# A change to a kernel

A Trainium2 kernel in raw Bass. Each change is traced through the code before it is run; then its result is given, and at the end why.

## The inputs

From the reference program:

~~~python
D_MODEL = 1024
BATCH = 1
SEQ = 256
DEPTH = 2
GRID_W = 64
CTX_LEN = 256
N_MIXERS = 4
Q_BLOCK = 128
ROPE_BASE = 10000.0
EPS = 1e-6
NEG_INF = -1e30
GQA_HEADS = 16
GQA_KV_HEADS = 4
GQA_HEAD_DIM = 64
MLA_HEADS = 16
MLA_NOPE_DIM = 64
MLA_ROPE_DIM = 32
MLA_V_DIM = 64
MLA_Q_LORA = 384
MLA_KV_LORA = 256
DIFF_HEADS = 8
DIFF_HEAD_DIM = 64
NA_HEADS = 16
NA_HEAD_DIM = 64
NA_ROWS = 8
NA_COLS = 16
NA_QROWS = Q_BLOCK // GRID_W
FFN_DIM = 2816
N_EVEN = (DEPTH + 1) // 2
N_ODD = DEPTH // 2
MIX_WIDTH = 1024
A_GROUPS = 4
A_GROUP_DIM = 128
A_WIDTH = A_GROUPS * A_GROUP_DIM
CHUNK = 128
SGU_LN_EPS = 1e-5
B_HEADS = 8
B_HEAD_DIM = 64
B_WIDTH = B_HEADS * B_HEAD_DIM
DECAY_LORA = 64
ICLR_LORA = 64
GATE_LORA = 128
B_IN = 3 * B_WIDTH + DECAY_LORA + ICLR_LORA + GATE_LORA
RWKV_GN_EPS = 64e-5
IN0 = 2 * A_WIDTH + B_IN
C_HEADS = 8
C_KV_HEADS = 2
C_GROUP = C_HEADS // C_KV_HEADS
C_HEAD_DIM = 64
C_WIDTH = C_HEADS * C_HEAD_DIM
KV_WIDTH = C_KV_HEADS * C_HEAD_DIM
N_BRANCH = 3
def setup_inputs(seed=0):
    out = dict(first_inputs(seed))
    for name, value in second_inputs(seed + 1).items():
        if name != "x":
            out[name + "_2"] = value
    return out
def setup_inputs(seed=0):
    import zlib
    import numpy as np
    out = dict(_drawn_inputs(seed))
    spreads = {}
    factors = {'norm1_g': 5.851,
     'gqa_q_norm_g': 8.0,
     'gqa_k_norm_g': 8.0,
     'mla_q_norm_g': 8.0,
     'mla_kv_norm_g': 8.0,
     'rwkv_w2_2': 4.327,
     'nsa_cmp_pos_k_2': 19.951,
     'moe_router_b_2': 3.997,
     'sgu_ln_b_2': 7.167,
     'rwkv_gn_b_2': 2.767}
    for name, (base, spread) in spreads.items():
        noise = np.random.default_rng([zlib.crc32(name.encode()), seed]).standard_normal(out[name].shape)
        drawn = base * np.exp(spread * noise) if base else spread * noise
        out[name] = jnp.asarray(drawn.astype(out[name].dtype))
    for name, factor in factors.items():
        out[name] = (out[name] * factor).astype(out[name].dtype)
    return out
~~~

## The kernel

This version passes the check below. Parts that the changes do not touch are left out, as marked.

~~~python
import math
from contextlib import ExitStack
import numpy as np
import concourse.bass as bass
from concourse import mybir
F32 = mybir.dt.float32
ALU = mybir.AluOpType
ACT = mybir.ActivationFunctionType
AX = mybir.AxisListType.X
SLOT = 2048
RING = 8
NCH = 22
C0W = 384
CRW = 1536
class Tok:
    def __init__(self, q, i):
        self.q, self.i = q, i
class Queue:
    def __init__(self, name):
        self.name, self.ops, self.marked, self.sem = name, [], set(), None
    def op(self, fn, w=()):
        w = [t for t in w if t is not None]
        for t in w:
            if isinstance(t, Tok):
                t.q.marked.add(t.i)
        self.ops.append((fn, w))
        return Tok(self, len(self.ops) - 1)
    def count(self):
        n, self.value = 0, []
        for i in range(len(self.ops)):
            n += i in self.marked
            self.value.append(n)
    def last(self):
        return Tok(self, len(self.ops) - 1) if self.ops else None
class DmaTok:
    def __init__(self, sem):
        self.sem, self.value = sem, 16
class Piece:
    def __init__(self, ap, chunk):
        self.ap, self.chunk = ap, chunk
class Chunk:
    def __init__(self, n, slot):
        self.n, self.slot, self.last = n, slot, None
class Bank:
    def __init__(self, i, ap):
        self.i, self.ap, self.free, self.busy = i, ap, [], False
def consts():
# ... lines 48 to 52 left out
    def perm(pairs, n=128):
        m = np.zeros((128, 128), np.float32)
        for dst, src, s in pairs:
            m[src, dst] = s
        return m
    def axial(half_n, rot):
        t = np.arange(256)
        row, col = (t // 64).astype(np.float32), (t % 64).astype(np.float32)
        half = rot // 2
        inv = (np.float32(10000.0) ** (-np.arange(0, half, 2, dtype=np.float32) / np.float32(half))).astype(np.float32)
        ar, ac = row[:, None] * inv, col[:, None] * inv
        ang = np.concatenate([ar, ar, ac, ac], -1).astype(np.float32)
        return np.cos(ang).T.astype(np.float32), np.sin(ang).T.astype(np.float32)
    def axial_pairs(base, rot):
        q = rot // 4
        out = []
        for i in range(q):
            out += [(base + i, base + q + i, -1.0), (base + q + i, base + i, 1.0),
                    (base + 2 * q + i, base + 3 * q + i, -1.0), (base + 3 * q + i, base + 2 * q + i, 1.0)]
        return out
# ... lines 73 to 96 left out
    nsa[:, 0:128] = perm(pairs)
    pos = np.arange(256, dtype=np.float32)
    inv = (np.float32(500000.0) ** (-np.arange(0, 16, 2, dtype=np.float32) / np.float32(16))).astype(np.float32)
    ang = (pos[:, None] * inv[None, :]).astype(np.float32)
    cc, ss = np.cos(ang).T, np.sin(ang).T
    for base in (0, 64):
        nsa[base:base + 64, 128:384] = 1.0
        nsa[base:base + 8, 128:384] = cc
        nsa[base + 8:base + 16, 128:384] = cc
        nsa[base:base + 8, 384:640] = ss
        nsa[base + 8:base + 16, 384:640] = ss
    neg = np.where(b > a, np.float32(-1e30), np.float32(0))
    nsa[:, 640:768] = neg
    nsa[:, 896:1024] = neg
    for t in range(2):
        ok = (np.arange(15)[None, :] * 16 + 31) <= (t * 128 + p)[:, None]
        nsa[:, 1024 + 15 * t:1039 + 15 * t] = np.where(ok, 0, np.float32(-1e30))
        nsa[:, 1056 + 15 * t:1071 + 15 * t] = ok
    moe = np.zeros((128, CRW), np.float32)
    for e in range(8):
        moe[e, 128 * e:128 * e + 128] = 1.0
        moe[:, 1024 + e] = 8 - e
    return {"c0": c0, "gqa": gqa, "mla": mla, "rw": rw, "nsa": nsa, "moe": moe}
class Prog:
    def __init__(self, nc, consts_shape):
        self.nc = nc
        self.q = {n: Queue(n) for n in ("pe", "act", "dve", "pool", "sp")}
        self.pieces, self.chunks, self.fill = [], [], SLOT
        self.vecs, self.vcol = [], 0
        self.dsems, self.inputs = [], []
        self.ctx = ExitStack()
    def sb(self, name, shape):
        return self.ctx.enter_context(self.nc.sbuf_tensor(name, shape, F32))
    def pe(self, fn, w=()):
        return self.q["pe"].op(fn, w)
    def mm(self, out, lhsT, rhs, start, stop, w=(), tr=False):
        used, w = [], list(w)
        for x in (lhsT, rhs):
            if isinstance(x, Piece):
                used.append(x.chunk)
                w.append(x.chunk)
        l = lhsT.ap if isinstance(lhsT, Piece) else lhsT
        r = rhs.ap if isinstance(rhs, Piece) else rhs
        t = self.pe(lambda e: e.matmul(out, l, r, start=start, stop=stop), w)
        for c in used:
            c.last = t
        return t
    def transpose(self, out, in_, ident, w=()):
        if not isinstance(in_, Piece):
            return self.pe(lambda e: e.transpose(out, in_, ident), w)
        in_.chunk.last = self.pe(lambda e: e.transpose(out, in_.ap, ident), list(w) + [in_.chunk])
        return in_.chunk.last
    def act(self, out, in_, func, w=(), **kw):
        return self.q["act"].op(lambda e: e.activation(out, in_, func, **kw), w)
    def stt(self, out, in0, s, in1, op0, op1, w=(), q="dve"):
        return self.q[q].op(lambda e: e.scalar_tensor_tensor(out=out, in0=in0, scalar=s, in1=in1, op0=op0, op1=op1), w)
    def tt(self, out, in0, in1, op, w=(), q="dve"):
        return self.q[q].op(lambda e: e.tensor_tensor(out, in0, in1, op), w)
    def ts(self, out, in0, s1, s2, op0, op1=None, w=(), q="dve"):
        if op1 is None:
            return self.q[q].op(lambda e: e.tensor_scalar(out, in0, s1, None, op0), w)
        return self.q[q].op(lambda e: e.tensor_scalar(out, in0, s1, s2, op0, op1), w)
    def cp(self, out, in_, w=(), q="dve"):
        if q == "act":
            return self.act(out, in_, ACT.Copy, w)
        return self.q[q].op(lambda e: e.tensor_copy(out, in_), w)
    def recip(self, out, in_, w=()):
        return self.q["dve"].op(lambda e: e.reciprocal(out, in_), w)
    def rmax(self, out, in_, w=(), negate=None):
        return self.q["dve"].op(lambda e: e.tensor_reduce(out, in_, AX, ALU.max, negate=negate), w)
    def rsum(self, out, in_, w=()):
        return self.q["dve"].op(lambda e: e.tensor_reduce(out, in_, AX, ALU.add), w)
    def memset(self, out, v, w=(), q="pool"):
        return self.q[q].op(lambda e: e.memset(out, v), w)
    def dma(self, out, in_, w=(), q="act"):
        t = DmaTok(len(self.dsems))
        self.dsems.append(None)
        self.q[q].op(lambda e: e.dma_start(out, in_).then_inc(self.dsems[t.sem], 16), w)
        return t
    def piece(self, fills, width, rows=128):
        if self.fill + width > SLOT:
# ... lines 178 to 182 left out
            self.q["sp"].op(lambda e: e.dma_start(self.ring[:, c.slot * SLOT:(c.slot + 1) * SLOT],
                                                  self.W[c.n, :, :]).then_inc(self.wsem[c.slot], 16), [old])
        c = self.chunks[-1]
        base = c.slot * SLOT + self.fill
        self.pieces.append((c.n, self.fill, fills))
        self.fill += width
        return Piece(self.ring[0:rows, base:base + width], c)
    def wt(self, name, idx, k, c0, cn=128):
        return self.piece([(name, idx, k * 128, 128, c0, cn, 0, 0)], cn)
    def vec(self, name, idx, n=1, rep=None):
        key = (name, idx, n, rep)
        for k, c in self.vecs:
            if k == key:
                return c
        c = self.vcol
        self.vecs.append((key, c))
        self.vcol += n
        return c
    def V(self, col, j=0):
        return self.VEC[:, col + j:col + j + 1]
    def bank(self, which="ring"):
        r = self.rings[which]
        b = self.banks[r[0]]
        r.append(r.pop(0))
        assert not b.busy, "bank still held"
        b.busy = True
        return b
    def free(self, b, *toks):
        b.busy, b.free = False, list(toks)
    def barrier(self):
        ts = [q.last() for n, q in self.q.items() if n in ("pe", "act", "dve", "pool")]
        self.bar = [t for t in ts if t]
        for n in ("pe", "act", "dve", "pool"):
            self.q[n].op(None, self.bar)
        return self.bar
    def emit(self):
        nc = self.nc
        for c in self.chunks[:-RING]:
            self.q["pe"].marked.add(c.last.i)
        for q in self.q.values():
            q.count()
            q.sem = self.ctx.enter_context(nc.semaphore(f"s_{q.name}"))
        self.wsem = [self.ctx.enter_context(nc.semaphore(f"s_w{i}")) for i in range(RING)]
        self.dsems = [self.ctx.enter_context(nc.semaphore(f"s_d{i}")) for i in range(len(self.dsems))]
        block = self.ctx.enter_context(nc.Block())
        def run(eng, names):
            for name in names:
                q, seen = self.q[name], {}
                for i, (fn, w) in enumerate(q.ops):
                    for t in w:
                        if isinstance(t, Chunk):
                            if name == "sp":
                                if t.last is None:
                                    continue
                                eng.wait_ge(self.wsem[t.slot], 16 * (t.n // RING + 1))
                                key, sem, v = "pe", self.q["pe"].sem, self.q["pe"].value[t.last.i]
                            else:
                                key, sem, v = ("w", t.slot), self.wsem[t.slot], 16 * (t.n // RING + 1)
                        elif isinstance(t, DmaTok):
                            key, sem, v = ("d", t.sem), self.dsems[t.sem], 16
                        else:
                            key, sem, v = t.q.name, t.q.sem, t.q.value[t.i]
                        if seen.get(key, 0) < v:
                            eng.wait_ge(sem, v)
                            seen[key] = v
                    if fn is not None:
                        ins = fn(eng)
                        if i in q.marked:
                            ins.then_inc(q.sem, 1)
                    elif i in q.marked:
                        eng.sem_inc(q.sem, 1)
        @block.sync
        def _(e):
            run(e, ["sp"])
        @block.scalar
        def _(e):
            run(e, ["act"])
        @block.vector
        def _(e):
            run(e, ["dve"])
        @block.gpsimd
        def _(e):
            run(e, ["pool"])
        @block.tensor
        def _(e):
            run(e, ["pe"])
def pipeline(n, stages):
    for i in range(n + len(stages) - 1):
        for s, f in enumerate(stages):
            if 0 <= i - s < n:
                f(i - s)
def build(nc, stop_after=None):
    P = Prog(nc, None)
    x = P.sb("x", [128, 8, 512])
    h = P.sb("h", [128, 8, 512])
    R1 = P.sb("R1", [128, 12288])
    R2 = P.sb("R2", [128, 12288])
    CR = P.sb("CR", [128, CRW])
    C0 = P.sb("C0", [128, C0W])
    P.VEC = P.sb("VEC", [128, 704])
    MOD = P.sb("MOD", [128, 2, 96])
    GS = P.sb("GS", [128, 2, 16])
    SC = P.sb("SC", [128, 16])
    RS = P.sb("RS", [128, 512])
    SM = P.sb("SM", [128, 320])
    P.ring = P.sb("ring", [128, RING * SLOT])
    P.banks = [Bank(i, P.ctx.enter_context(nc.psum_tensor(f"ps{i}", [128, 512], F32))) for i in range(8)]
    P.rings = {"ring": list(range(8))}
    ident, ones, blk = C0[:, 0:128], C0[:, 128:256], C0[:, 256:384]
    SQ = R2[:, 11264:12288].rearrange("p (a n) -> p a n", a=2)
    mm, pe, act, stt, tt, ts, cp, V = P.mm, P.pe, P.act, P.stt, P.tt, P.ts, P.cp, P.V
    dC = P.dma(C0[:, :], nc_in(P, "const_c0", (128, C0W)))
    P.VECD = True
    dX = P.dma(x[:, :, :], nc_in(P, "xt", (128, 8, 512)))
    cc_in = nc_in(P, "cc", (128, 16))
    dS = P.dma(SC[:, :], cc_in)
    dV = DmaTok(len(P.dsems))
    P.dsems.append(None)
    P.q["act"].op(lambda e: e.dma_start(P.VEC[:, 0:P.vcol], P.VECdram).then_inc(P.dsems[dV.sem], 16))
    tS = act(SC[:, :], SC[:, :], ACT.Silu, [dS])
    eps = P.vec("#1e-6", None)
    zero = P.vec("#0", None)
    state = {"sq": [None, None], "crdma": None}
    def load_consts(name, w):
        state["cr"] = P.dma(CR[:, 0:w], nc_in(P, "const_" + name, (128, CRW))[:, 0:w])
        return state["cr"]
    def ada(layer, parts):
        toks = []
        adab = P.vec("ada_b", (layer,), 48)
        for m in parts:
            b = P.bank()
            for j in range(8):
                for k in range(8):
                    t = mm(b.ap[:, 2 * j:2 * j + 2], P.wt("ada_w", (layer,), k, m * 1024 + j * 128),
                           SC[:, 2 * k:2 * k + 2], k == 0, k == 7, b.free + [tS])
            o = MOD[:, layer, 16 * m:16 * m + 16].rearrange("p (j s) -> p j s", s=2)
            bias = P.VEC[:, adab + 8 * m:adab + 8 * m + 8].rearrange("p (j o) -> p j o", o=1).broadcast_to([128, 8, 2])
            t = tt(o, b.ap[:, 0:16].rearrange("p (j s) -> p j s", s=2), bias, ALU.add, [t, dV])
            P.free(b, t)
            if m in (1, 4):
# ... lines 323 to 337 left out
        tr = act(RS[:, 0:N], RS[:, 0:N], ACT.Exp, [t], scale=-0.5)
# ... lines 339 to 349 left out
    def mod_norm(layer, which, t0, N, w):
        sh = 0 if which == 0 else 3
        both = N == 512
        def col(base, k, s):
            return 2 * k + (1 if both and s == 0 else 0)
        return norm(lambda k: x[:, k, t0:t0 + N], lambda k: h[:, k, t0:t0 + N], 8, N, 1024, w,
                    lambda k, s: GS[:, which, col(0, k, s):col(0, k, s) + 1],
                    segs=SEG2 if both else [(0, 256)],
                    shift=lambda k, s: MOD[:, layer, 16 * sh + col(0, k, s):16 * sh + col(0, k, s) + 1])
    def gate_cols(layer, m, j, both):
        b = 16 * m + 2 * j
        if both:
            return [(0, 256, MOD[:, layer, b + 1:b + 2]), (256, 256, MOD[:, layer, b:b + 1])]
        return [(256, 256, MOD[:, layer, b:b + 1])]
# ... lines 364 to 376 left out
    def conv_ffn(layer, t0, N, w):
        S = N // 256
        cw = [P.vec("ffn_conv_w", (layer, i), 44) for i in range(3)]
        cb = P.vec("ffn_conv_b", (layer,), 44)
        hid = R1[:, 0:22 * N].rearrange("p (j n) -> p j n", n=N)
        U = R2[:, 0:4 * N].rearrange("p (a n) -> p a n", n=N)
# ... lines 383 to 421 left out
    def attention(heads, nk, q_ap, k_ap, v_ap, scale, PB, PT, out, w, extra=None):
# ... lines 423 to 427 left out
        st = [dict() for _ in range(heads)]
        mx = SM[:, 0:32].rearrange("p (a n) -> p a n", n=8)
        def scores(hd):
# ... lines 431 to 460 left out
            for i in range(nq):
                t2 = ts(pb[:, spans[i]:spans[i] + 128 * nk[i]], pb[:, spans[i]:spans[i] + 128 * nk[i]],
                        sm[:, 4 + i:5 + i], None, ALU.mult, w=[t])
                s["norm"].append(t2)
        def turn(hd):
            s = st[hd]
            pb, pt = PB[:, hd % 2, :], PT[:, hd % 2, :]
            banks = [P.bank() for _ in range(nT)]
            tl = {}
            for kt, (q0, at) in enumerate(pts):
                b = banks[at // 512]
                for i in range(q0, nq):
                    o = at % 512 + 128 * (i - q0)
                    src = pb[:, spans[i] + 128 * kt:spans[i] + 128 * kt + 128]
                    t = P.transpose(b.ap[:, o:o + 128], src, ident, b.free + [s["norm"][-1], dC])
                    tl[at // 512] = (t, o + 128)
            s["tr"] = t
            s["pt"] = []
            pv_free = st[hd - 2]["pv"] if hd >= 2 else None
            for i, b in enumerate(banks):
                t, wd = tl[i]
                t = cp(pt[:, 512 * i:512 * i + wd], b.ap[:, 0:wd], [t, pv_free], q="act" if i % 2 else "dve")
                P.free(b, t)
                s["pt"].append(t)
        def values(hd):
            s = st[hd]
            if hd % 2 == 0:
                s["O"] = P.bank()
            else:
                s["O"] = st[hd - 1]["O"]
            b, half = s["O"], (hd % 2) * 64
            for kt, (q0, at) in enumerate(pts):
                t = mm(b.ap[half:half + 64, 128 * q0:128 * nq], v_ap(hd, kt),
                       PT[:, hd % 2, at:at + 128 * (nq - q0)], kt == 0, kt == len(pts) - 1,
                       b.free + s["pt"])
            s["pv"] = t
            if hd % 2:
                t = cp(out(hd // 2), b.ap[:, 0:128 * nq], [t] + list(w), q="act")
                P.free(b, t)
                s["out"] = t
        pipeline(heads, [scores, turn, values])
        return [st[heads - 1]["out"]]
    def qk_tile(N, psrc, gcol, dst, perm, cos, sin, ropes, scratch, w):
        pass
    crd = load_consts("gqa", 640)
    mod_toks = ada(0, [0, 1])
    th = mod_norm(0, 0, 0, 512, [dX] + mod_toks)
    Q = R1[:, 0:4096].rearrange("p (j n) -> p j n", n=512)
    KD = R1[:, 4096:6144].rearrange("p (j n) -> p j n", n=512)
    KT = R1[:, 6144:7168].rearrange("p (j n) -> p j n", n=512)
    TMP = R1[:, 7168:9216].rearrange("p (j n) -> p j n", n=512)
    VT = R2[:, 0:1024].rearrange("p (j n) -> p j n", n=256)
# ... lines 513 to 515 left out
    def q_proj(m):
        s = qs[m]
        s["b"] = b = P.bank()
        for k in range(8):
            t = mm(b.ap[:, :], P.wt("gqa_w_in", (0,), k, m * 128), h[:, k, :], k == 0, k == 7, b.free + th)
        s["t"] = t
        s["sq"] = act(TMP[:, m % 2, :], b.ap[:, :], ACT.Square, [t, qs[m - 2]["ss"] if m >= 2 else None])
    def q_norm(m):
        s = qs[m]
        b2 = P.bank()
        s["ss"] = mm(b2.ap[:, :], blk, TMP[:, m % 2, :], True, True, b2.free + [s["sq"]])
        r = TMP[:, 2 + m % 2, :]
        t = act(r, b2.ap[:, :], ACT.Ln, [s["ss"], qs[m - 2]["fin"] if m >= 2 else None], scale=1.0 / 64, bias=V(eps))
        P.free(b2, t)
        t = act(r, r, ACT.Exp, [t], scale=-0.5)
        s["dst"] = Q[:, m, :] if m < 8 else KT[:, m - 8, :]
        s["n"] = stt(s["dst"], s["b"].ap[:, :], V(gq if m < 8 else gk), r, ALU.mult, ALU.mult, [t])
        P.free(s["b"], s["n"])
    def q_rope(m):
        s = qs[m]
        b = P.bank()
        d = s["dst"][:, 256:512]
        t = mm(b.ap[:, 0:256], perm, d, True, True, b.free + [s["n"], crd])
        t1 = tt(TMP[:, 2 + m % 2, 0:256], b.ap[:, 0:256], sin, ALU.mult, [t])
        P.free(b, t1)
        t2 = tt(d, d, cos, ALU.mult, [t1], q="pool")
        s["fin"] = tt(d, d, TMP[:, 2 + m % 2, 0:256], ALU.add, [t1, t2])
# ... lines 543 to 545 left out
        for half in range(2):
# ... lines 547 to 554 left out
    PB = R2[:, 1024:4096].rearrange("p (a n) -> p a n", a=2)
    PT = R2[:, 4096:7168].rearrange("p (a n) -> p a n", a=2)
    ada_rest = []
    def b64(hd):
        return 64 * (hd % 2)
# ... lines 560 to 565 left out
    tr = project_residual("gqa_w_out", (0,), lambda k: h[:, k, :], 8, 512, 0,
                          lambda j: gate_cols(0, 2, j, True), ta + am)
    P.barrier()
    th = mod_norm(0, 1, 0, 512, tr + am)
    tr = conv_ffn(0, 0, 512, th)
# ... lines 571 to 573 left out
    crd = load_consts("mla", 640)
    am = ada(1, [0, 1, 2])
    th = mod_norm(1, 0, 0, 512, tr + am)
    K = R1[:, 0:8192].rearrange("p (j n) -> p j n", n=512)
    Q = R1[:, 8192:12288].rearrange("p (j n) -> p j n", n=256)
    VT = R2[:, 0:4096].rearrange("p (j n) -> p j n", n=1024)
    CQ = R2[:, 8192:8960].rearrange("p (j n) -> p j n", n=256)
    CK = R2[:, 8960:9984].rearrange("p (j n) -> p j n", n=512)
    KR = R2[:, 9984:10496]
# ... lines 583 to 606 left out
    def rope96(d, j, w):
        b = P.bank()
        t = mm(b.ap[0:96, 0:256], perm, d, True, True, b.free + w + [crd])
        t1 = tt(T2[0:96, j % 2, :], b.ap[0:96, 0:256], sin, ALU.mult, [t, t2free[j % 2]])
        P.free(b, t1)
        t2 = tt(d, d, cos, ALU.mult, [t1], q="pool")
        t2free[j % 2] = tt(d, d, T2[0:96, j % 2, :], ALU.add, [t1, t2])
        return t2free[j % 2]
# ... lines 615 to 618 left out
    def q_up(hd):
        s = hs[hd]
        b = P.bank()
        for k in range(3):
            t = mm(b.ap[0:96, 0:256], P.wt("mla_w_uq", (0,), k, 96 * hd, 96), CQ[:, k, :], k == 0, k == 2, b.free + tq)
        s["q"] = cp(Q[0:96, hd, :], b.ap[0:96, 0:256], [t], q="act")
        P.free(b, s["q"])
    def q_rot(hd):
        hs[hd]["q"] = rope96(Q[0:96, hd, :], hd, [hs[hd]["q"]])
# ... lines 628 to 636 left out
    for half in range(2):
# ... lines 638 to 645 left out
    PB = R2[:, 4096:6144].rearrange("p (a n) -> p a n", a=2)
    PT = R2[:, 6144:8192].rearrange("p (a n) -> p a n", a=2)
# ... lines 648 to 653 left out
    tr = project_residual("mla_w_out", (0,), lambda k: h[:, k, 256:512], 8, 256, 256,
                          lambda j: gate_cols(1, 2, j, False), ta + am)
    P.barrier()
    th = mod_norm(1, 1, 256, 256, tr + am)
    tr = conv_ffn(1, 256, 256, th)
    P.barrier()
    X = lambda k: x[:, k, 256:512]
    H = lambda k: h[:, k, 256:512]
    def plain_norm(name, idx, w):
        g = P.vec(name, idx, 8)
        return norm(X, H, 8, 256, 1024, w, lambda k, s: V(g, k))
    tr = plain_norm("final_norm_g", None, tr)
# ... lines 666 to 672 left out
def nc_in(P, name, shape):
    a = P.nc.dram_tensor(name, shape, F32, kind="ExternalInput").ap()
    P.inputs.append(name)
    return a
def finish(P, x):
    nc = P.nc
    out = nc.dram_tensor("out", (128, 8, 512), F32, kind="ExternalOutput").ap()
    P.barrier()
    t = P.dma(out, x[:, :, :])
    P.q["act"].op(None, [t])
    P.W = nc_in(P, "W", (len(P.chunks), 128, SLOT))
    P.VECdram = nc_in(P, "vec", (128, P.vcol))
    P.emit()
    return P
def second(P, L, stop_after):
    nc = P.nc
    x, h, R1, R2, CR, C0, SM, SQ = (L[n] for n in ("x", "h", "R1", "R2", "CR", "C0", "SM", "SQ"))
    ident, ones, blk, eps, state = (L[n] for n in ("ident", "ones", "blk", "eps", "state"))
    load_consts, plain_norm, project_residual, X, H = (
        L[n] for n in ("load_consts", "plain_norm", "project_residual", "X", "H"))
    mm, act, stt, tt, ts, cp, V = P.mm, P.act, P.stt, P.tt, P.ts, P.cp, P.V
    def bc(ap, shape):
        return ap.broadcast_to(shape)
    def r3(ap, n):
        return ap.rearrange("p (a n) -> p a n", n=n)
    def col3(ap, n):
        return ap.rearrange("p (a o) -> p a o", o=1).broadcast_to([ap.shape[0], ap.shape[1], n])
    def row3(ap, a):
        n = ap.shape[1]
        return ap.rearrange("p (o n) -> p o n", o=1).broadcast_to([ap.shape[0], a, n])
    def swiglu(wg, wu, wd, idx, tiles, scale=None):
        hid = r3(R1[:, 0:tiles * 256], 256)
        sg = r3(R2[:, 0:512], 256)
        last = state.setdefault("sg", [None, None])
        out = []
        for j in range(tiles):
            bs = []
            for name in (wg, wu):
                b = P.bank()
                for k in range(8):
                    t = mm(b.ap[:, 0:256], P.wt(name, idx, k, j * 128), H(k), k == 0, k == 7,
                           b.free + state["hw"])
                bs.append((b, t))
            t = act(sg[:, j % 2, :], bs[0][0].ap[:, 0:256], ACT.Silu, [bs[0][1], last[j % 2]])
            P.free(bs[0][0], t)
            if scale is not None:
                t = tt(sg[:, j % 2, :], sg[:, j % 2, :], scale, ALU.mult, [t], q="pool")
            t = tt(hid[:, j, :], bs[1][0].ap[:, 0:256], sg[:, j % 2, :], ALU.mult,
                   [t, bs[1][1]] + state.get("hidfree", []))
            last[j % 2] = t
            P.free(bs[1][0], t)
            out.append(t)
        t = project_residual(wd, idx, lambda k: hid[:, k, :], tiles, 256, 256, None, [out[-1]])
        state["hidfree"] = [P.q["pe"].last()]
        return t
    crd = load_consts("rw", 1280)
    rows = nc_in(P, "sgu_rows", (3, 512))
    LG, LB = x[:, 0:4, 128:256], x[:, 4:8, 128:256]
    BS, WM = h[:, 4:8, 0:128], h[:, 4:8, 128:256]
    dr = [P.dma(d, rows[i:i + 1, :].broadcast_to([128, 512]).rearrange("p (a n) -> p a n", n=128))
          for i, d in enumerate((LG, LB, BS))]
    th = plain_norm("e_norm_mix_2", (0,), [])
    YA = lambda g: h[:, g, 0:256]
# ... lines 736 to 742 left out
    VN = [x[:, 4 * t:4 * t + 4, 0:128] for t in range(2)]
# ... lines 744 to 783 left out
    LL = R1[:, 3584:4616].rearrange("p (f c n) -> p f c n", f=4, c=2)
    KK, AA, G, KAP, RHO, KH, BH = (r3(R1[:, 4616 + 1024 * i:5640 + 1024 * i], 256) for i in range(7))
# ... lines 786 to 788 left out
    TH, SG = R2[:, 4096:4352], R2[:, 4352:4608]
    EX = [R2[:, 5120 + 256 * i:5376 + 256 * i] for i in range(4)]
# ... lines 791 to 805 left out
    R, KP, VV = (lambda f: PBm[:, f, :]), (lambda f: PBm[:, 4 + f, :]), (lambda f: PBm[:, 8 + f, :])
# ... lines 807 to 811 left out
    CE = -math.exp(-0.5)
# ... lines 813 to 834 left out
        tG = cp(G[:, f, :], b.ap[:, 0:256], [t])
# ... lines 836 to 851 left out
    MID = SM[:, 96:104].rearrange("p (f c) -> p f c", c=2)
    NMID = SM[:, 104:112].rearrange("p (f c) -> p f c", c=2)
    EC = SM[:, 112:116]
# ... lines 855 to 874 left out
    VT = r3(R2[:, 0:1024], 512)
# ... lines 876 to 883 left out
    MB, MZ, MX, MQ, MM, MAK, MRK, MRB = (r3(R2[:, 2048 + 1024 * i:3072 + 1024 * i], 128) for i in range(8))
    WT, NU = R2[:, 10240:10752], R2[:, 10752:11264]
# ... lines 886 to 888 left out
    Y = KK
# ... lines 890 to 914 left out
        tX = []
# ... lines 916 to 1014 left out
    tr = project_residual("e_w_out_2", (0,), lambda k: h[:, k, 0:256], 8, 256, 256, None, [ty, tya])
# ... lines 1016 to 1019 left out
    tr = swiglu("ffn_w_gate_2", "ffn_w_up_2", "ffn_w_down_2", (0,), 22)
# ... lines 1021 to 1023 left out
    crd = load_consts("nsa", 1088)
    th = plain_norm("o_norm_mix_2", (0,), tr)
    QN, QR = r3(R1[:, 0:1024], 256), r3(R1[:, 1024:2048], 256)
    KS, KW = r3(R1[:, 2048:2560], 256), r3(R1[:, 2560:3072], 256)
    KC, VC, KST, KWT = (R1[:, 3072 + 256 * i:3328 + 256 * i] for i in range(4))
    VS = [r3(R1[:, 4096 + 256 * i:4352 + 256 * i], 128) for i in range(2)]
    BG, CG, HD = (r3(R1[:, 4608 + 1024 * i:5632 + 1024 * i], 256) for i in range(3))
    ZC = r3(R1[:, 7680:7680 + 4 * 258], 258)
    Z2 = [R1[:, 8720 + 512 * i:9232 + 512 * i].rearrange("p (g n) -> p g n", g=2) for i in range(2)]
    ZP = [R1[:, 9744 + 480 * i:10224 + 480 * i] for i in range(2)]
    HC = [R1[:, 10704 + 60 * i:10764 + 60 * i] for i in range(2)]
    KCM = R1[:, 10824:10854]
    VCM = R1[:, 10856:10984]
    TP = [R1[:, 10984 + 256 * i:11240 + 256 * i] for i in range(2)]
    GL = SM[:, 120:168]
    def proj(c0, dst, func=None):
        b = P.bank()
        for k in range(8):
            t = mm(b.ap[:, 0:256], P.wt("o_w_in_2", (0,), k, c0), H(k), k == 0, k == 7, b.free + th)
        t = cp(dst, b.ap[:, 0:256], [t], q="act")
        P.free(b, t)
        return t
    def proj_tok(c0, n, dst, func):
        w = [P.wt("o_w_in_2", (0,), k, c0, n) for k in range(8)]
        for c in range(2):
            b = P.bank()
            for k in range(8):
                t = mm(b.ap[:, 0:n], H(k)[:, 128 * c:128 * c + 128], w[k], k == 0, k == 7, b.free + th)
            t = act(dst(c), b.ap[:, 0:n], func, [t])
            P.free(b, t)
        return t
    tfree = [None, None]
    def rope(src, dst, i, w):
        b = P.bank()
        t = mm(b.ap[:, 0:256], CR[:, 0:128], src, True, True, b.free + [w, crd])
        t = tt(TP[i % 2], b.ap[:, 0:256], CR[:, 384:640], ALU.mult, [t, tfree[i % 2]])
        P.free(b, t)
        t2 = tt(dst, src, CR[:, 128:384], ALU.mult, [w, t, crd])
        tfree[i % 2] = tt(dst, dst, TP[i % 2], ALU.add, [t, t2])
        return tfree[i % 2]
# ... lines 1064 to 1073 left out
        for half in range(2):
# ... lines 1075 to 1079 left out
    pos = [P.vec("nsa_cmp_pos_k_2", (0,), 16), P.vec("nsa_cmp_pos_v_2", (0,), 16)]
# ... lines 1081 to 1090 left out
        bs = [P.bank() for _ in range(2)]
# ... lines 1092 to 1126 left out
    STT = SM[:, 168:168 + 96].rearrange("p (a n) -> p a n", a=2)
    st = [dict() for _ in range(8)]
    spans = [(0, 128), (128, 256)]
    ready = [tqr, tkd, tvs, tgl, tcm, tcm2, tq[3]]
    def scores(hd):
# ... lines 1132 to 1179 left out
        s["fin"] = t
    def turn(hd):
        s = st[hd]
        pb, pt = PBb[:, hd % 2, :], PTb[:, hd % 2, :]
        pf = [st[hd - 2]["pv"]] if hd >= 2 else []
        s["pt"] = []
        for br in range(2):
            b = P.bank()
            for at, src in ((0, 0), (128, 128), (256, 256)):
                t = P.transpose(b.ap[:, at:at + 128], pb[:, 384 * br + src:384 * br + src + 128], ident,
                                b.free + [s["fin"]])
            t = cp(pt[:, 384 * br:384 * br + 384], b.ap[:, 0:384], [t] + pf, q="act" if br else "dve")
            P.free(b, t)
            s["pt"].append(t)
        b = P.bank()
        for i in range(2):
            t = P.transpose(b.ap[0:15, 128 * i:128 * i + 128], pb[:, 768 + 15 * i:783 + 15 * i], ident,
                            b.free + [s["fin"]])
        s["tr"] = t
        t = cp(pt[0:15, 768:1024], b.ap[0:15, 0:256], [t] + pf, q="act")
        P.free(b, t)
        s["pt"].append(t)
    def values(hd):
        s = st[hd]
        g, f, o = hd // 4, hd // 2, 64 * (hd % 2)
        s["O"] = b = P.bank() if hd % 2 == 0 else st[hd - 1]["O"]
        pt = PTb[:, hd % 2, :]
        out = b.ap[o:o + 64, :]
        mm(out[:, 0:256], VCM[0:15, 64 * g:64 * g + 64], pt[0:15, 768:1024], True, False, b.free + s["pt"])
        for br in range(2):
            v = VS[1 - br]
            mm(out[:, 0:256], v[:, 0, 64 * g:64 * g + 64], pt[:, 384 * br:384 * br + 256], False, False)
            t = mm(out[:, 128:256], v[:, 1, 64 * g:64 * g + 64], pt[:, 384 * br + 256:384 * br + 384],
                   False, br == 1)
        s["pv"] = t
        if hd % 2:
            t = cp(h[:, f, 0:256], b.ap[:, 0:256], [t], q="act")
            P.free(b, t)
            s["out"] = t
    pipeline(8, [scores, turn, values])
    tr = project_residual("o_w_out_2", (0,), lambda k: h[:, k, 0:256], 8, 256, 256, None, [st[7]["out"], tyd])
    P.barrier()
    if stop_after == "ho":
        return
    crd = load_consts("moe", 1032)
    LGT, G2 = R2[:, 4096:4112], R2[:, 4112:4128]
    RB = R2[:, 4128:4136]
    drb = P.dma(RB, nc_in(P, "router_b", (1, 8)).broadcast_to([128, 8]))
    th = plain_norm("o_norm_ffn_2", (0,), tr)
    state["hw"] = th
    wr = [P.wt("moe_router_2", (0,), k, 0, 8) for k in range(8)]
    b = P.bank()
    for c in range(2):
        for k in range(8):
            t = mm(b.ap[:, 8 * c:8 * c + 8], H(k)[:, 128 * c:128 * c + 128], wr[k], k == 0, k == 7, b.free + th)
    lg, gg = r3(LGT, 8), r3(G2, 8)
    io = row3(CR[:, 1024:1032], 2)
    t = tt(lg, r3(b.ap[:, 0:16], 8), row3(RB, 2), ALU.add, [t, drb])
    P.free(b, t)
    W4 = R2[:, 4144:4208]
    oh1, oh2, tmp, m = r3(W4[:, 0:16], 8), r3(W4[:, 16:32], 8), r3(W4[:, 32:48], 8), W4[:, 48:56]
    def top(src, oh, mcol, w):
        t = P.rmax(mcol, src, w)
        t = tt(oh, src, col3(mcol, 8), ALU.is_equal, [t])
        t = tt(oh, oh, io, ALU.mult, [t, crd])
        t = P.rmax(m[:, 6:8], oh, [t])
        return tt(oh, oh, col3(m[:, 6:8], 8), ALU.is_equal, [t])
    t = top(lg, oh1, m[:, 0:2], [t])
    t = stt(tmp, oh1, -1e30, lg, ALU.mult, ALU.add, [t])
    t = top(tmp, oh2, m[:, 2:4], [t])
    t = tt(m[:, 2:4], m[:, 2:4], m[:, 0:2], ALU.subtract, [t])
    t = act(m[:, 2:4], m[:, 2:4], ACT.Exp, [t])
    t = ts(m[:, 4:6], m[:, 2:4], 1.0, None, ALU.add, w=[t])
    t = P.recip(m[:, 4:6], m[:, 4:6], [t])
    t = tt(m[:, 2:4], m[:, 2:4], m[:, 4:6], ALU.mult, [t])
    t = tt(oh1, oh1, col3(m[:, 4:6], 8), ALU.mult, [t])
    t = tt(oh2, oh2, col3(m[:, 2:4], 8), ALU.mult, [t])
    t = tt(gg, oh1, oh2, ALU.add, [t])
    b = P.bank()
    for c in range(2):
        t = P.transpose(b.ap[0:8, 128 * c:128 * c + 128], gg[:, c, :], ident, b.free + [t])
    GT = R2[0:8, 4352:4608]
    t = cp(GT, b.ap[0:8, 0:256], [t])
    P.free(b, t)
    GB = r3(R2[:, 4608:6656], 256)
    for e in range(8):
        b = P.bank()
        tg = mm(b.ap[:, 0:256], CR[0:8, 128 * e:128 * e + 128], GT, True, True, b.free + [t])
        tg = cp(GB[:, e, :], b.ap[:, 0:256], [tg], q="act")
        P.free(b, tg)
    P.barrier()
    for e in range(8):
        tr = swiglu("moe_w_gate_2", "moe_w_up_2", "moe_w_down_2", (0, e), 11, GB[:, e, :])
    P.barrier()
    tr = plain_norm("final_norm_2", None, tr)
    for k in range(8):
        cp(X(k), H(k), tr, q="act")
def pack(P, inputs):
    f = lambda n: np.asarray(inputs[n])
    W = np.zeros((len(P.chunks), 128, SLOT), np.float32)
    for n, at, fills in P.pieces:
        for name, idx, r0, rn, c0, cn, ro, co in fills:
            W[n, ro:ro + rn, at + co:at + co + cn] = f(name)[idx][r0:r0 + rn, c0:c0 + cn]
    vec = np.zeros((128, P.vcol), np.float32)
    for (name, idx, n, rep), c in P.vecs:
        if name[0] == "#":
            vec[:, c] = np.float32(name[1:])
            continue
        a = f(name)
        a = a if idx is None else a[idx]
        a = a.reshape(-1)
        if rep:
            a = np.concatenate([a] * rep)
        vec[:, c:c + n] = a.reshape(n, 128).T
    xt = np.concatenate([f("ctx")[0], f("x")[0]], 0).T.reshape(8, 128, 512).transpose(1, 0, 2)
    cc = np.stack([f("c")[0], f("c_ctx")], 1).reshape(8, 128, 2).transpose(1, 0, 2).reshape(128, 16)
    arrays = {"W": W, "vec": vec, "xt": np.ascontiguousarray(xt), "cc": np.ascontiguousarray(cc)}
    for k, v in consts().items():
        if "const_" + k in P.inputs:
            arrays["const_" + k] = v
    for k, fn in EXTRA.items():
        if k in P.inputs:
            arrays[k] = fn(inputs)
    return arrays
EXTRA = {}
# ... lines 1305 to 1308 left out
def kernel(**inputs):
    import concourse.bacc as _bacc
    from concourse.bass_utils import run_bass_kernel_spmd as _run
    nc = _bacc.Bacc("TRN2", target_bir_lowering=False, num_devices=1)
    P = build(nc, STOP)
    r = _run(nc, [pack(P, inputs)], core_ids=[0])
    o = r.results[0]["out"]
    return np.ascontiguousarray(o[:, :, 256:512].transpose(1, 0, 2).reshape(1, 1024, 256).transpose(0, 2, 1))
STOP = None
~~~

## The check

Each version is built for the chip and then run in the instruction-level simulator with its race detector on. The run must end, and the outputs must be finite and agree with the reference within bounds. A version can fail by a data race, a semaphore race, a deadlock, NaN or inf, wrong values, a read of memory that it has not written, or a refusal by the build. The simulator fills memory that was never written with NaN and refuses most reads of bytes that still belong to an earlier tile.

## Change 1, to the kernel above

~~~diff
--- before.py
+++ after.py
@@ -113,9 +113,10 @@
         nsa[:, 1024 + 15 * t:1039 + 15 * t] = np.where(ok, 0, np.float32(-1e30))
         nsa[:, 1056 + 15 * t:1071 + 15 * t] = ok
     moe = np.zeros((128, CRW), np.float32)
+    moe[:, 0:256] = np.arange(256)[None, :]
+    moe[:, 256:384] = a < b
     for e in range(8):
-        moe[e, 128 * e:128 * e + 128] = 1.0
-        moe[:, 1024 + e] = 8 - e
+        moe[:, 384 + e] = 8 - e
     return {"c0": c0, "gqa": gqa, "mla": mla, "rw": rw, "nsa": nsa, "moe": moe}
 class Prog:
     def __init__(self, nc, consts_shape):
@@ -225,32 +226,50 @@
         self.wsem = [self.ctx.enter_context(nc.semaphore(f"s_w{i}")) for i in range(RING)]
         self.dsems = [self.ctx.enter_context(nc.semaphore(f"s_d{i}")) for i in range(len(self.dsems))]
         block = self.ctx.enter_context(nc.Block())
+        def wait(eng, name, t, seen):
+            if isinstance(t, Chunk):
+                if name == "sp":
+                    eng.wait_ge(self.wsem[t.slot], 16 * (t.n // RING + 1))
+                    key, sem, v = "pe", self.q["pe"].sem, self.q["pe"].value[t.last.i]
+                else:
+                    key, sem, v = ("w", t.slot), self.wsem[t.slot], 16 * (t.n // RING + 1)
+            elif isinstance(t, DmaTok):
+                key, sem, v = ("d", t.sem), self.dsems[t.sem], 16
+            else:
+                key, sem, v = t.q.name, t.q.sem, t.q.value[t.i]
+            if seen.get(key, 0) < v:
+                eng.wait_ge(sem, v)
+                seen[key] = v
+        def part(eng, q, i, seen):
+            while i < len(q.ops):
+                fn, w = q.ops[i]
+                if fn == "end":
+                    return i
+                if fn == "if":
+                    flag, bound, tok = w
+                    wait(eng, q.name, tok, seen)
+                    v = eng.value_load(flag, min_val=0, max_val=256)
+                    with eng.If(v > bound):
+                        end = part(eng, q, i + 1, dict(seen))
+                    skipped = q.value[end] - q.value[i]
+                    if skipped:
+                        with eng.Else():
+                            eng.sem_inc(q.sem, skipped)
+                    i = end + 1
+                    continue
+                for t in w:
+                    wait(eng, q.name, t, seen)
+                if fn is not None:
+                    ins = fn(eng)
+                    if i in q.marked:
+                        ins.then_inc(q.sem, 1)
+                elif i in q.marked:
+                    eng.sem_inc(q.sem, 1)
+                i += 1
+            return i
         def run(eng, names):
             for name in names:
-                q, seen = self.q[name], {}
-                for i, (fn, w) in enumerate(q.ops):
-                    for t in w:
-                        if isinstance(t, Chunk):
-                            if name == "sp":
-                                if t.last is None:
-                                    continue
-                                eng.wait_ge(self.wsem[t.slot], 16 * (t.n // RING + 1))
-                                key, sem, v = "pe", self.q["pe"].sem, self.q["pe"].value[t.last.i]
-                            else:
-                                key, sem, v = ("w", t.slot), self.wsem[t.slot], 16 * (t.n // RING + 1)
-                        elif isinstance(t, DmaTok):
-                            key, sem, v = ("d", t.sem), self.dsems[t.sem], 16
-                        else:
-                            key, sem, v = t.q.name, t.q.sem, t.q.value[t.i]
-                        if seen.get(key, 0) < v:
-                            eng.wait_ge(sem, v)
-                            seen[key] = v
-                    if fn is not None:
-                        ins = fn(eng)
-                        if i in q.marked:
-                            ins.then_inc(q.sem, 1)
-                    elif i in q.marked:
-                        eng.sem_inc(q.sem, 1)
+                part(eng, self.q[name], 0, {})
         @block.sync
         def _(e):
             run(e, ["sp"])
@@ -285,6 +304,7 @@
     SC = P.sb("SC", [128, 16])
     RS = P.sb("RS", [128, 512])
     SM = P.sb("SM", [128, 320])
+    P.FLAG = P.ctx.enter_context(nc.sbuf_tensor("FLAG", [128, 1], mybir.dt.int32))
     P.ring = P.sb("ring", [128, RING * SLOT])
     P.banks = [Bank(i, P.ctx.enter_context(nc.psum_tensor(f"ps{i}", [128, 512], F32))) for i in range(8)]
     P.rings = {"ring": list(range(8))}
@@ -1221,23 +1241,30 @@
     P.barrier()
     if stop_after == "ho":
         return
-    crd = load_consts("moe", 1032)
-    LGT, G2 = R2[:, 4096:4112], R2[:, 4112:4128]
-    RB = R2[:, 4128:4136]
+    crd = load_consts("moe", 392)
+    W4 = R2[:, 9216:9600]
+    lg, gg, mk, pos = (r3(W4[:, 16 * i:16 * i + 16], 8) for i in range(4))
+    oh1, oh2, tmp = (r3(W4[:, 64 + 16 * i:80 + 16 * i], 8) for i in range(3))
+    m, RB = W4[:, 112:124], W4[:, 128:136]
     drb = P.dma(RB, nc_in(P, "router_b", (1, 8)).broadcast_to([128, 8]))
     th = plain_norm("o_norm_ffn_2", (0,), tr)
-    state["hw"] = th
     wr = [P.wt("moe_router_2", (0,), k, 0, 8) for k in range(8)]
     b = P.bank()
     for c in range(2):
         for k in range(8):
             t = mm(b.ap[:, 8 * c:8 * c + 8], H(k)[:, 128 * c:128 * c + 128], wr[k], k == 0, k == 7, b.free + th)
-    lg, gg = r3(LGT, 8), r3(G2, 8)
-    io = row3(CR[:, 1024:1032], 2)
+    io = row3(CR[:, 384:392], 2)
     t = tt(lg, r3(b.ap[:, 0:16], 8), row3(RB, 2), ALU.add, [t, drb])
     P.free(b, t)
-    W4 = R2[:, 4144:4208]
-    oh1, oh2, tmp, m = r3(W4[:, 0:16], 8), r3(W4[:, 16:32], 8), r3(W4[:, 32:48], 8), W4[:, 48:56]
+    HT = R1[:, 6144:8192].rearrange("p (c n) -> p c n", c=2)
+    for c in range(2):
+        for half in range(2):
+            b = P.bank()
+            for k in range(4):
+                tt_ = P.transpose(b.ap[:, 128 * k:128 * k + 128], H(4 * half + k)[:, 128 * c:128 * c + 128], ident,
+                                  b.free + th)
+            tHT = cp(HT[:, c, 512 * half:512 * half + 512], b.ap[:, :], [tt_], q="act")
+            P.free(b, tHT)
     def top(src, oh, mcol, w):
         t = P.rmax(mcol, src, w)
         t = tt(oh, src, col3(mcol, 8), ALU.is_equal, [t])
@@ -1247,31 +1274,133 @@
     t = top(lg, oh1, m[:, 0:2], [t])
     t = stt(tmp, oh1, -1e30, lg, ALU.mult, ALU.add, [t])
     t = top(tmp, oh2, m[:, 2:4], [t])
+    tmk = tt(mk, oh1, oh2, ALU.add, [t])
     t = tt(m[:, 2:4], m[:, 2:4], m[:, 0:2], ALU.subtract, [t])
     t = act(m[:, 2:4], m[:, 2:4], ACT.Exp, [t])
     t = ts(m[:, 4:6], m[:, 2:4], 1.0, None, ALU.add, w=[t])
     t = P.recip(m[:, 4:6], m[:, 4:6], [t])
     t = tt(m[:, 2:4], m[:, 2:4], m[:, 4:6], ALU.mult, [t])
-    t = tt(oh1, oh1, col3(m[:, 4:6], 8), ALU.mult, [t])
-    t = tt(oh2, oh2, col3(m[:, 2:4], 8), ALU.mult, [t])
-    t = tt(gg, oh1, oh2, ALU.add, [t])
+    t = tt(oh1, oh1, col3(m[:, 4:6], 8), ALU.mult, [t, tmk])
+    t = tt(oh2, oh2, col3(m[:, 2:4], 8), ALU.mult, [t, tmk])
+    tgg = tt(gg, oh1, oh2, ALU.add, [t])
     b = P.bank()
-    for c in range(2):
-        t = P.transpose(b.ap[0:8, 128 * c:128 * c + 128], gg[:, c, :], ident, b.free + [t])
-    GT = R2[0:8, 4352:4608]
-    t = cp(GT, b.ap[0:8, 0:256], [t])
+    before = CR[:, 256:384]
+    mm(b.ap[:, 0:8], before, mk[:, 0, :], True, True, b.free + [tmk, crd])
+    mm(b.ap[:, 8:16], ones, mk[:, 0, :], True, False)
+    mm(b.ap[:, 8:16], before, mk[:, 1, :], False, True)
+    mm(b.ap[:, 16:24], ones, mk[:, 0, :], True, False)
+    t = mm(b.ap[:, 16:24], ones, mk[:, 1, :], False, True)
+    tpos = cp(pos, r3(b.ap[:, 0:16], 8), [t])
+    t = P.rmax(m[:, 8:9], b.ap[:, 16:24], [t])
     P.free(b, t)
-    GB = r3(R2[:, 4608:6656], 256)
-    for e in range(8):
-        b = P.bank()
-        tg = mm(b.ap[:, 0:256], CR[0:8, 128 * e:128 * e + 128], GT, True, True, b.free + [t])
-        tg = cp(GB[:, e, :], b.ap[:, 0:256], [tg], q="act")
-        P.free(b, tg)
+    tflag = cp(P.FLAG[:, :], m[:, 8:9], [t])
+    XS = R1[:, 0:6144].rearrange("p (e k n) -> p e k n", e=8, k=8)
+    HID = [r3(R1[:, 8192 + 1056 * i:9248 + 1056 * i], 96) for i in range(2)]
+    SGS = [R1[:, 10304 + 384 * i:10688 + 384 * i] for i in range(2)]
+    PP, PG = r3(R2[:, 0:1536], 96), r3(R2[:, 1536:3072], 96)
+    PGT = r3(R2[:, 3072:5120], 256)
+    YT = [r3(R2[:, 5120 + 768 * i:5888 + 768 * i], 96) for i in range(2)]
+    YS = [R2[:, 6656 + 1024 * i:7680 + 1024 * i] for i in range(2)]
     P.barrier()
-    for e in range(8):
-        tr = swiglu("moe_w_gate_2", "moe_w_up_2", "moe_w_down_2", (0, e), 11, GB[:, e, :])
-    P.barrier()
-    tr = plain_norm("final_norm_2", None, tr)
+    def experts(s0, C):
+        for e in range(8):
+            for c in range(2):
+                ts(PP[:, 2 * e + c, 0:C], CR[:, s0:s0 + C], pos[:, c, e:e + 1], mk[:, c, e:e + 1],
+                   ALU.is_equal, ALU.mult)
+                tP = ts(PG[:, 2 * e + c, 0:C], CR[:, s0:s0 + C], pos[:, c, e:e + 1], gg[:, c, e:e + 1],
+                        ALU.is_equal, ALU.mult)
+            bs = [P.bank() for _ in range(2)]
+            for k in range(8):
+                b = bs[k // 4]
+                o = b.ap[:, 96 * (k % 4):96 * (k % 4) + C]
+                for c in range(2):
+                    t = mm(o, HT[:, c, 128 * k:128 * k + 128], PP[:, 2 * e + c, 0:C], c == 0, c == 1, b.free + [tP])
+            for i, b in enumerate(bs):
+                tx = cp(XS[:, e, 4 * i:4 * i + 4, 0:C], r3(b.ap[:, 0:384], 96)[:, :, 0:C], [t],
+                        q="act" if i else "dve")
+                P.free(b, tx)
+            b = P.bank()
+            for c in range(2):
+                t = P.transpose(b.ap[0:C, 128 * c:128 * c + 128], PG[:, 2 * e + c, 0:C], ident, b.free)
+            tG = cp(PGT[0:C, e, :], b.ap[0:C, 0:256], [t], q="act")
+            P.free(b, tG)
+        tX = [P.q["act"].last(), P.q["dve"].last()]
+        st = [dict() for _ in range(8)]
+        groups = [(0, 4), (4, 4), (8, 3)]
+        free = [None, None]
+        def up(e):
+            s = st[e]
+            hid = HID[e % 2]
+            hf = [st[e - 2]["down"]] if e >= 2 else []
+            for gi, (j0, n) in enumerate(groups):
+                bs = []
+                for name in ("moe_w_gate_2", "moe_w_up_2"):
+                    b = P.bank()
+                    for j in range(n):
+                        for k in range(8):
+                            t = mm(b.ap[:, 96 * j:96 * j + C], P.wt(name, (0, e), k, 128 * (j0 + j)),
+                                   XS[:, e, k, 0:C], k == 0, k == 7, b.free + tX)
+                    bs.append((b, t))
+                sg = r3(SGS[gi % 2], 96)[:, 0:n, 0:C]
+                t = act(sg, r3(bs[0][0].ap[:, 0:384], 96)[:, 0:n, 0:C], ACT.Silu, [bs[0][1], free[gi % 2]])
+                P.free(bs[0][0], t)
+                t = tt(hid[:, j0:j0 + n, 0:C], r3(bs[1][0].ap[:, 0:384], 96)[:, 0:n, 0:C], sg, ALU.mult,
+                       [t, bs[1][1]] + hf)
+                free[gi % 2] = t
+                P.free(bs[1][0], t)
+            s["hid"] = t
+        def down(e):
+            s = st[e]
+            s["yt"] = []
+            yf = [st[e - 2]["turn"]] if e >= 2 else []
+            for half in range(2):
+                b = P.bank()
+                for i in range(4):
+                    for k in range(11):
+                        t = mm(b.ap[:, 96 * i:96 * i + C], P.wt("moe_w_down_2", (0, e), k, 128 * (4 * half + i)),
+                               HID[e % 2][:, k, 0:C], k == 0, k == 10, b.free + [s["hid"]])
+                s["down"] = t
+                t = cp(YT[e % 2][:, 4 * half:4 * half + 4, 0:C], r3(b.ap[:, 0:384], 96)[:, :, 0:C], [t] + yf,
+                       q="act")
+                P.free(b, t)
+                s["yt"].append(t)
+        def turn(e):
+            s = st[e]
+            s["ys"] = []
+            yf = [st[e - 2]["scat"]] if e >= 2 else []
+            for half in range(2):
+                b = P.bank()
+                for i in range(4):
+                    t = P.transpose(b.ap[0:C, 128 * i:128 * i + 128], YT[e % 2][:, 4 * half + i, 0:C], ident,
+                                    b.free + s["yt"])
+                s["turn"] = t
+                t = cp(YS[e % 2][0:C, 512 * half:512 * half + 512], b.ap[0:C, :], [t] + yf)
+                P.free(b, t)
+                s["ys"].append(t)
+        def scatter(e):
+            s = st[e]
+            for q in range(4):
+                b = P.bank()
+                for i in range(2):
+                    k = 2 * q + i
+                    t = mm(b.ap[:, 256 * i:256 * i + 256], YS[e % 2][0:C, 128 * k:128 * k + 128], PGT[0:C, e, :],
+                           True, True, b.free + s["ys"])
+                s["scat"] = t
+                xx = x[:, 2 * q:2 * q + 2, 256:512]
+                t = tt(xx, r3(b.ap[:, :], 256), xx, ALU.add, [t, st[e - 1]["x%d" % q] if e else None])
+                s["x%d" % q] = t
+                P.free(b, t)
+        pipeline(8, [up, down, turn, scatter])
+        P.barrier()
+    experts(0, 96)
+    tflag.q.marked.add(tflag.i)
+    for q in P.q.values():
+        q.ops.append(("if", (P.FLAG[0:1, 0:1], 96, tflag)))
+    experts(96, 96)
+    experts(192, 64)
+    for q in P.q.values():
+        q.ops.append(("end", None))
+    tr = plain_norm("final_norm_2", None, [])
     for k in range(8):
         cp(X(k), H(k), tr, q="act")
 def pack(P, inputs):
~~~

### Trace

1. The diff in order.
 - `consts`: the `moe` table becomes iota in columns 0:256, `a < b` in 256:384 and `8 - e` in 384:392.
 - `emit`: the wait code moves into `wait`; `part` walks a queue and understands `"if"` and `"end"` records; the `t.last is None` skip goes.
 - `build`: new int32 SBUF tensor `FLAG` [128, 1].
 - Router: scratch moves to `W4 = R2[:, 9216:9600]`; `HT` goes to R1 6144:8192; the picks mask `mk`, positions `pos`, the per-expert maximum and `FLAG` are computed.
 - Expert part: `experts(s0, C)` runs unconditionally for slots 0..95, then for 96..191 and 192..255 between `"if"` and `"end"` records appended to all five queues.
 - Tail: `plain_norm("final_norm_2", None, [])` with no tokens.

2. SBUF space. Words per partition: x 4096, h 4096, R1 12288, R2 12288, CR 1536, C0 384, VEC 704, MOD 192, GS 32, SC 16, RS 512, SM 320, ring 16384. The sum is 52848 words, or 211392 bytes. The usable amount the Trainium skill gives under "SBUF — State Buffer" is about 208 KiB. `FLAG` adds 4 bytes before any padding, leaving about 1,400. It fits.

3. Is the new layout of R1 and R2 disjoint? `XS` takes 8*8*96 = 6144 words, R1 0:6144. `HT` ends at 8192, `HID` at 8192 + 2112 = 10304, `SGS` at 11072. In R2, PP and PG end at 3072, PGT at 5120, YT at 6656, YS at 8704, and W4 sits at 9216:9600, below SQ at 11264. `load_consts("moe", 392)` covers iota, `before` and `io` (384:392). No overlap is found.

4. Positions and flag. `mm(b.ap[:, 0:8], before, mk[:, 0, :], True, True, ...)` counts earlier tokens in block 0. Columns 8:16 add all of block 0 to the prefix in block 1. Columns 16:24 hold totals. Each accumulation group closes before the next start flag, so a start clears no open group. `tpos` and the rmax wait on the last matmul. `tflag` writes `FLAG` on all 128 partitions, and all engines read `P.FLAG[0:1, 0:1]` only after `wait(eng, q.name, tok, seen)` on `tflag`, which is marked explicitly. The flag read is ordered.

5. Expert pipeline, trip i: up(i), down(i-1), turn(i-2), scatter(i-3). HID reuse: up(2) waits `st[0]["down"]`, set in trip 1. YT reuse: down(2) in trip 3 waits `st[0]["turn"]`, set in trip 2. YS reuse: turn(2) in trip 4 waits `st[0]["scat"]`, set in trip 3. The last expert, e = 7, waits on 5's tokens likewise. The PG transpose carries only `b.free`, but the matmuls before it on PE waited `tP`, the later of the two DVE ops. Copies fill XS[.., 0:C] before `up`, which waits `tX`. Nothing unordered appears here.

6. The removed `if t.last is None: continue`. Could a ring slot be waited on with no last use? `emit` itself evaluates `c.last.i` for every chunk in `self.chunks[:-RING]`, and these are the chunks an SP refill refers to, so a None there would already stop the build. The sp chunk loads issued inside the region serve only PE uses inside it, and nothing after `"end"` prints a `P.wt`. The skip's removal has no effect.

7. Semaphore counts around the records. `count()` adds one for every marked index, whatever the operation. In `part`, an ordinary marked operation increments by `then_inc` or `sem_inc`. The `"if"` path ends in `i = end + 1; continue`, and neither branch increments for index i: `skipped = q.value[end] - q.value[i]` excludes the mark at i. So can an `"if"` record become marked?

8. Marks come from `op` when a token is in `w`. `barrier` takes `q.last()` of pe, act, dve and pool, and passes these to `op`, which marks them. For PE, ACT and DVE, `experts(96, 96)` adds real operations before its barrier. For Pool, go through `experts`: `ts(...)` defaults to q="dve", every `tt` defaults to dve, `cp` uses dve or act, and there is no memset. The old Pool multiplication in `swiglu` is no longer called. So Pool receives nothing from `experts` except the barrier record.

9. Pool's queue by hand, with n the count before. The barrier ending `experts(0, 96)` appends record B0 at index p. Next `("if", ...)` is p+1. The barrier at the end of `experts(96, 96)` calls `last()`, which returns Tok(pool, p+1), the `"if"` record itself, and marks it. It appends B1 at p+2. The barrier of `experts(192, 64)` marks B1 and appends B2 at p+3. `"end"` is p+4. Values: value[p] = n, value[p+1] = n+1, value[p+2] = n+2, value[p+3] = n+2.

10. Flag above 96: Pool enters the body, having reached n. Its first operation is B1, whose waits include Tok(pool, p+1), that is Pool's own semaphore at n+1. Nothing ever supplies the increment: the only increment nearby is B1's own `eng.sem_inc`, issued after the wait. PE, ACT and DVE block on the same value in their B1. This path hangs.

11. Flag at or below 96: `Else` issues `sem_inc(q.sem, skipped)`, with skipped = value[p+4] - (n+1). The semaphore thus arrives at value[p+4] - 1. Does anything later wait on Pool? `finish` calls `P.barrier()`, which takes Pool's `last()`. If `norm`, left out, adds no Pool operation, that is `"end"` at p+4, marked by this barrier: value[p+4] = n+3, skipped = 2, actual n+2, awaited n+3. If `norm` adds Pool operations, the awaited value moves up with their increments and the deficit stays one. ACT then never passes this barrier and never issues the output DMA. This path hangs too.

12. Can a previous wait hide this, through `seen`? `seen` holds at most n for Pool at this point, or values already short by one, so `seen.get(key, 0) < v` is true and the wait is emitted. For the other three engines the `"if"` record stays unmarked, since real work follows it before any `last()`; they have no shortfall of this kind.

13. Remaining places. The final norm has no tokens, but the barrier ending `experts(0, 96)` lies outside the branch and orders x for the skipped path. In the `Else`, the sequencer's increment could run ahead of engine work, as "PSUM — Partial Sum Buffer" in the Trainium skill warns for increments on sequencer instructions; each engine has waited on its own last token in that barrier, so its count is complete first. Whether `norm` touches W4 is in omitted lines.

14. Weighing: layout, positions and the expert pipeline close. The Pool count is short by exactly one on both sides of the branch, independent of data and schedule. The forecast is a run that never ends, at B1 if some expert has over 96 tokens, otherwise at the barrier in `finish`.

Verdict before the run: it deadlocks (chance of passing: 4 in 100).

### Result

The version deadlocked.

~~~text
DeadlockException: Deadlock detected!
simulate(): machine quiescent with 4 timeline(s) still parked — deadlock:
  The program has branches, so an instruction said to be still to come may never run.
  Core 0: DVE is stuck at I-6909 (EventSemaphore, just after kernel.py:153): s_pool (Sem103) is 102 and must be >= 103. PL I-7212 (EventSemaphore, just after kernel.py:251) would have added 1, but PL has gone past it and it hasn't run.
  Core 0: PL is stuck at I-7223 (EventSemaphore): s_pool (Sem103) is 102 and must be >= 103. PL I-7212 (EventSemaphore, just after kernel.py:251) would have added 1, but PL has gone past it and it hasn't run.
  Core 0: PE is stuck at I-20892 (EventSemaphore, just after kernel.py:141): s_pool (Sem103) is 102 and must be >= 103. PL I-7212 (EventSemaphore, just after kernel.py:251) would have added 1, but PL has gone past it and it hasn't run.
  Core 0: ACT is stuck at I-3773 (DMACopy, kernel.py:175): s_pool (Sem103) is 102 and must be >= 103. PL I-7212 (EventSemaphore, just after kernel.py:251) would have added 1, but PL has gone past it and it hasn't run.
~~~

## Trying a fix

Steps 8, 9 and 11 found it: s_pool stands at 102 and four engines need 103, ACT at a DMACopy, likely the output one. The marked `"if"` record adds nothing. A repair must supply that count before branching, and also a marked `"end"`'s count, which only `Else` supplies.

~~~diff
--- before.py
+++ after.py
@@ -245,8 +245,12 @@
                 fn, w = q.ops[i]
                 if fn == "end":
+                    if i in q.marked:
+                        eng.sem_inc(q.sem, 1)
                     return i
                 if fn == "if":
                     flag, bound, tok = w
                     wait(eng, q.name, tok, seen)
+                    if i in q.marked:
+                        eng.sem_inc(q.sem, 1)
                     v = eng.value_load(flag, min_val=0, max_val=256)
                     with eng.If(v > bound):
~~~

With n before the branch, Pool reaches n+1 at `"if"`. The skipped path adds 2; the taken path adds one at B1 and one at `"end"`, so both reach n+3. Pool has waited for its own earlier work in B0, so the early increment signals nothing unfinished. The remaining risk is a fault that the hang hid: wrong values in the new expert part or a race after the skipped branch. That weighs less than the exact match of the counts. Chance of passing: 80 in 100.

The patched version passed the check.

The run confirms that the count now closes and the output agrees on the path that this input takes, very likely the skipped one; the patched version was not run on a chip. The patch cures the fault and gives up nothing. The try's "must supply that count before branching" is too strict: the count could also be supplied at the start of the body and in `Else`, as long as it comes ahead of B1's wait. The increment at `"end"` inside the body was likely not executed, so that hunk is not proven. The forecast's n+3 on both paths assumes that the left-out `norm` adds no Pool operation.

## Why change 1 failed

The deciding rule comes from the code: each unit that `count` puts into `value` needs one increment on whichever path runs. Before the change, `run` walked one straight list and gave every marked index its increment, by `then_inc` or `eng.sem_inc`, so a record marked by `barrier` was always paid for.

A chip would hang too, because no instruction that it can reach supplies the missing unit.

The trace in hindsight. The forecast was right. Steps 7 to 11 decided it, with the gap of one worked out in step 11.

The result settles the skipped path, very likely the one taken by this input. The taken path's hang at B1 is not run.

Step 14's "short by exactly one on both sides" holds at B1. On the taken path a marked `"end"` would also get no increment, making the full shortfall two. Step 7 did not look at `"end"`; the patched version covers it. Step 11 handled the left-out `norm` by cases, and both give one.

Step 6's "these are the chunks an SP refill refers to" rests on left-out lines in `piece`. The recounted 52848 words and about 1,400 spare bytes in step 2 hold.

To carry over. When control records are added to queues whose semaphore values are counted ahead, check whether `last()` can mark a record on an engine with no work in the branch, or with none between the branch and the next barrier, and add up the increments on each path for both the opening and the closing record.
